# A change to a kernel

A Trainium2 kernel in raw Bass. Each change is traced through the code before it is run; then its result is given, and at the end why.

## The inputs

From the reference program:

~~~python
D_MODEL = 1024
BATCH = 1
SEQ = 2048
DEPTH = 1
CHUNK = 64
RMS_EPS = 1e-6
GDN_HEADS = 8
GDN_DK = 128
GDN_DV = 128
GDN_CONV = 4
SWA_HEADS = 16
SWA_KV_HEADS = 2
SWA_HEAD_DIM = 64
SWA_WINDOW = 128
SWA_BAND_CHUNKS = SWA_WINDOW // CHUNK
REL_BUCKETS = 32
REL_MAX_DIST = 128
GDN_QK_W = GDN_HEADS * GDN_DK
GDN_V_W = GDN_HEADS * GDN_DV
GDN_CONV_CH = 2 * GDN_QK_W + GDN_V_W
SWA_Q_W = SWA_HEADS * SWA_HEAD_DIM
SWA_KV_W = SWA_KV_HEADS * SWA_HEAD_DIM
IN_SPLITS = (GDN_QK_W, GDN_QK_W, GDN_V_W, GDN_HEADS, GDN_HEADS, GDN_V_W,
             SWA_Q_W, SWA_KV_W, SWA_KV_W, SWA_Q_W, D_MODEL, D_MODEL)
D_IN = sum(IN_SPLITS)
SPLIT_POINTS = tuple(int(v) for v in np.cumsum(IN_SPLITS)[:-1])
kernel_name = "hybrid_gdn_swa_sink_gated_merge"
_drawn_inputs = setup_inputs
def setup_inputs(seed: int = 0) -> dict:
    key = jax.random.key(seed)
    ks = jax.random.split(key, 14)
    f32 = jnp.float32
    nrm = jax.random.normal
    x = nrm(ks[0], (BATCH, SEQ, D_MODEL), f32)
    norm_w = 1.0 + 0.02 * nrm(ks[1], (DEPTH, D_MODEL), f32)
    w_in = nrm(ks[2], (DEPTH, D_MODEL, D_IN), f32) * D_MODEL ** -0.5
    conv_w = nrm(ks[3], (DEPTH, GDN_CONV, GDN_CONV_CH), f32) * GDN_CONV ** -0.5
    a_log = jnp.log(jax.random.uniform(ks[4], (DEPTH, GDN_HEADS), f32, minval=1.0, maxval=16.0))
    dt = jnp.exp(jax.random.uniform(ks[5], (DEPTH, GDN_HEADS), f32,
                                    minval=math.log(1e-3), maxval=math.log(1e-1)))
    dt_bias = dt + jnp.log(-jnp.expm1(-dt))
    gdn_norm_w = 1.0 + 0.02 * nrm(ks[6], (DEPTH, GDN_DV), f32)
    attn_sinks = nrm(ks[7], (DEPTH, SWA_HEADS), f32)
    w_o_a = nrm(ks[8], (DEPTH, GDN_V_W, D_MODEL), f32) * GDN_V_W ** -0.5
    w_o_b = nrm(ks[9], (DEPTH, SWA_Q_W, D_MODEL), f32) * SWA_Q_W ** -0.5
    w_out = nrm(ks[10], (DEPTH, D_MODEL, D_MODEL), f32) * D_MODEL ** -0.5
    rel_bias = 0.5 * nrm(ks[11], (REL_BUCKETS, SWA_HEADS), f32)
    final_norm_w = 1.0 + 0.02 * nrm(ks[12], (D_MODEL,), f32)
    return {"x": x, "norm_w": norm_w, "w_in": w_in, "conv_w": conv_w, "a_log": a_log,
            "dt_bias": dt_bias, "gdn_norm_w": gdn_norm_w, "attn_sinks": attn_sinks,
            "w_o_a": w_o_a, "w_o_b": w_o_b, "w_out": w_out, "rel_bias": rel_bias,
            "final_norm_w": final_norm_w}
def setup_inputs(seed=0):
    import zlib
    import numpy as np
    out = dict(_drawn_inputs(seed))
    spreads = {}
    factors = {'norm_w': 4.999, 'gdn_norm_w': 8.0, 'attn_sinks': 8.0, 'final_norm_w': 2.887}
    for name, (base, spread) in spreads.items():
        noise = np.random.default_rng([zlib.crc32(name.encode()), seed]).standard_normal(out[name].shape)
        drawn = base * np.exp(spread * noise) if base else spread * noise
        out[name] = __import__('jax').numpy.asarray(drawn.astype(out[name].dtype))
    for name, factor in factors.items():
        out[name] = (out[name] * factor).astype(out[name].dtype)
    return out
~~~

## The kernel

This version passes the check below. Parts that the changes do not touch are left out, as marked.

~~~python
from contextlib import ExitStack
import numpy as np
import concourse.bass as bass
from concourse import mybir
P = 128
D = 1024
KT = D // P
SEQ = 2048
TB = 512
NB = SEQ // TB
NT = TB // P
H = 8
# ... lines 13 to 17 left out
EPS = 1e-6
# ... lines 19 to 23 left out
OUT_TILES = 8
# ... lines 25 to 32 left out
IDENT, UPTO, AFTER, NEGSTRICT, ONES = range(5)
G, BETA, EGC, EGL, ETAIL = range(5)
class Chain:
    def __init__(self, eng, sem, base):
        self.eng, self.sem, self.base, self.k = eng, sem, base, 0
# ... lines 38 to 45 left out
def build_program(nc, x, w_tiles, norm_w, gdn_norm_w, decay_bias, step_const, bias, final_w, masks, out):
    with ExitStack() as ctx:
        def sb(name, shape, dt=F32):
            return ctx.enter_context(nc.sbuf_tensor(name, shape, dt))
        def sem(name, n=None):
            if n is None:
                return ctx.enter_context(nc.semaphore(name))
            return [ctx.enter_context(nc.semaphore(f"{name}{i}")) for i in range(n)]
        hT_hi = sb("hT_hi", [P, KT, TB], F32R)
        hT_lo = sb("hT_lo", [P, KT, TB], F32R)
        oa_hi = sb("oa_hi", [P, H, TB], F32R)
        oa_lo = sb("oa_lo", [P, H, TB], F32R)
# ... lines 58 to 77 left out
        mk = sb("mk", [P, 5, P])
        fw = sb("fw", [P, D])
        bias_sb = sb("bias_sb", [P, 2, 2, P])
        stc = sb("stc", [P, 2, 3 * CONV + 1])
        nw = sb("nw", [P, KT])
# ... lines 83 to 86 left out
        pa = sb("pa", [P, 6, NT, H])
        sc_all = sb("sc_all", [P, 5, NT, H])
# ... lines 89 to 94 stand in the diff
        qo = sb("qo", [P, 2, NT])
        rqo = sb("rqo", [P, 2, NT])
# ... lines 97 to 110 left out
        x_sb = area1[:, :].rearrange("p (t c) -> p t c", t=NT)
        merged = area1[:, :].rearrange("p (c t) -> p c t", c=KT)
# ... lines 113 to 131 left out
        y_out = area2[:, 0:8 * TB].rearrange("p (t c) -> p t c", t=NT)
        junk2 = area2[:, 8 * TB:10 * TB]
        h32 = [scratch(10), scratch(11)]
# ... lines 135 to 139 left out
        bank = [ctx.enter_context(nc.psum_tensor(f"bank{i}", [P, TB], F32)) for i in range(8)]
# ... lines 141 to 149 left out
        z_read = sem("z_read", 2)
        x_landed = sem("x_landed")
        x_ssq = sem("x_ssq")
        x_mean = sem("x_mean")
        x_rstd = sem("x_rstd")
        x_normed = sem("x_normed")
        xt_done = sem("xt_done", 2)
        h32_ready = sem("h32_ready", 2)
        h_hi = sem("h_hi", 2)
        h_lo = sem("h_lo", 2)
# ... lines 160 to 168 left out
        g_ready = sem("g_ready")
        cums = sem("cums")
# ... lines 171 to 173 left out
        zraw_free = sem("zraw_free")
        tanh_z = sem("tanh_z", 5)
        silu_ready = sem("silu_ready", 3)
        head_dve_done = sem("head_dve_done")
# ... lines 178 to 215 left out
        ot_done = sem("ot_done")
# ... lines 217 to 223 left out
        pv_read = sem("pv_read", 2)
        merged_ready = sem("merged_ready")
# ... lines 226 to 231 stand in the diff
        y_rstd = sem("y_rstd")
        y_ready2 = sem("y_final")
        y_stored = sem("y_stored")
# ... lines 235 to 239 left out
        def _(sp):
            for s in range(2):
                sp.dma_start(w_raw[:, s, :], w_tiles[s]).then_inc(w_landed[s], 16)
            with sp.Fori(0, NB) as b:
                with sp.Fori(0, PAIRS) as u:
                    used = sp.snap(b * PAIRS + u + 1)
                    for s in range(2):
                        sp.wait_ge(hi_ready[s], used)
                        sp.wait_ge(lo_ready[s], used)
                        sp.dma_start(w_raw[:, s, :], w_tiles[bass.ds(u * 2 + (2 + s), 1)].rearrange("o p n -> p (o n)")
                                     ).then_inc(w_landed[s], 16)
        @block.gpsimd
        def _(pool):
            pool.memset(kb[:, :], 0.0).then_inc(zeroed, 1)
            pool.memset(vb[:, :], 0.0).then_inc(zeroed, 1)
            pool.memset(qbd[:, :, :, :], 0.0).then_inc(zeroed, 1)
# ... lines 256 to 263 stand in the diff
                pool.wait_ge(hi_ready[s], n)
                pool.tensor_tensor(w_lo[:, s, :], w_raw[:, s, :], w_hi[:, s, :].bitcast(F32),
                                   ALU.subtract).then_inc(lo_ready[s], 1)
            def power(dst, src, n, src_ready, value, ready):
                pool.wait_ge(src_ready, value)
# ... lines 269 to 278 stand in the diff
                for k in range(HEAD_TILES):
                    low_part(k % 2, u0 + (k // 2 + 2))
                def decays(par, n1):
# ... lines 282 to 287 stand in the diff
                        tiles = iter(())
                    else:
                        tiles = iter([(k % 2, k // 2 + 2) for k in range(HEAD_TILES)])
                    def low(n):
                        for _ in range(n):
# ... lines 293 to 297 left out
                    pool.tensor_tensor(dec_n, dec, mk[:, NEGSTRICT:NEGSTRICT + 1, :].to_broadcast([P, NT, P]),
                                       ALU.mult).then_inc(decn_ready, 1)
# ... lines 300 to 316 left out
                with pool.Fori(0, H) as c:
                    u = pool.snap(b * PAIRS + c * (GATE_TILES // 2) + (PRO_TILES + H * HEAD_TILES) // 2)
                    for k in range(GATE_TILES):
# ... lines 320 to 326 stand in the diff
            act.dma_start(fw[:, :], final_w).then_inc(const_in, 16)
            act.dma_start(nw[:, :], norm_w).then_inc(const_in, 16)
# ... lines 329 to 331 left out
            def high_part(s, n, n16):
                act.wait_ge(w_landed[s], n16)
                act.activation(w_hi[:, s, :], w_raw[:, s, :], ACT.Copy).then_inc(hi_ready[s], 1)
# ... lines 335 to 337 left out
            for s in range(2):
                high_part(s, 1, 16)
# ... lines 340 to 360 stand in the diff
                    product(k, ub, ub16)
                    act.activation(dst[:, CH:CH + TB], bank[k][:, :], ACT.Copy).then_inc(z_read[k], 1)
                product(0, ub + 1, ub16 + 16)
                act.activation(ba_t, bank[0][:, :], ACT.Copy).then_inc(z_read[0], 1)
                product(1, ub + 1, ub16 + 16)
                act.activation(st4[:, 0:1], bank[1][:, 0:1], ACT.Copy).then_inc(z_read[1], 1)
                for v in range(2):
                    act.wait_ge(vwin_t[v], b1)
                    act.activation(vwin[:, v * NT:(v + 1) * NT, :], bch(2 + v), ACT.Copy).then_inc(vwin_ready, 1)
                act.wait_ge(pre_exp, b1)
                ch.inc(act.activation(pa[:, 2, :, :], ba[:, :, 0:H], ACT.Exp, scale=-1.0))
                act.activation(pa[:, 3, :, :], pa[:, 1, :, :], ACT.Exp).then_inc(exps, 1)
                act.wait_ge(sp_in, b1)
                act.activation(pa[:, 1, :, :], pa[:, 4, :, :], ACT.Ln).then_inc(lns, 1)
                act.wait_ge(cums, b1)
                act.activation(sc_all[:, EGC:ETAIL + 1, :, :].rearrange("p q t h -> p (q t h)"),
                               bank[5][:, 0:3 * NT * H], ACT.Exp).then_inc(ecums, 1)
                assert ch.k == ACT_PRO
                def project(par, n1, hh, u, u16, v):
                    act.wait_ge(head_dve_done, n1)
                    act.wait_ge(ot_done, n1)
# ... lines 382 to 385 left out
                    def conv_exp(i):
                        act.wait_ge(conv_ready[i], n1)
                        act.activation(ez[i % 2], qkv[:, par, i, :], ACT.Tanh, scale=0.5).then_inc(tanh_z[i], 1)
                    def conv_in(i):
                        product(i % 2, u + i // 2, u16 + (i // 2) * 16)
                        act.activation(zraw[:, i, CONV - 1:], bank[i % 2][:, :], ACT.Copy).then_inc(z_read[i % 2], 1)
                    act.wait_ge(zraw_free, n1)
                    conv_in(0)
                    yield
                    act.wait_ge(z_read[1], v)
# ... lines 396 to 399 left out
                    act.wait_ge(z_read[0], v)
# ... lines 401 to 407 left out
                    act.activation(qbd[DH:P, par, :, CH:P], zq[DH:P], ACT.Copy, scale=DH ** -0.5).then_inc(z_read[1], 1)
# ... lines 409 to 412 left out
                    for i in (3, 4):
# ... lines 414 to 416 left out
                        act.activation(ez[i % 2], bank[slot][:, :], ACT.Tanh, scale=0.5).then_inc(tanh_z[i], 1)
                        yield
                def head(par, n1, fill):
# ... lines 420 to 422 left out
                    def squares(dst, src, ready, i, junk):
                        act.wait_ge(tr_done[i], n1)
                        for t in range(NT):
                            ins = act.activation(junk[:, t, :], src[:, t, :], ACT.Square,
                                                 accum_out=dst[:, t:t + 1])
# ... lines 428 to 432 left out
                    def p_copy(l):
                        act.wait_ge(p_done, n7 + (l + 1))
                        act.activation(p_sb[l % 2], bch(5), ACT.Copy).then_inc(p_ready, 1)
                    def pt_copy(l):
# ... lines 437 to 439 left out
                        act.activation(pt_sb[l % 2], bch(6), ACT.Copy).then_inc(pt_ready, 1)
# ... lines 441 to 457 left out
                    def softmax_exp(g):
                        act.wait_ge(nmx_ready[g], n1)
                        for t in range(NT):
                            act.activation(lg[:, t, :], lg[:, t, :], ACT.Exp, bias=nmx[:, t:t + 1],
                                           accum_out=psum_row[:, t:t + 1])
                        act.activation(esink[:, :], nmx[:, :], ACT.Exp, bias=sink).then_inc(exp_ready[g], 1)
                    def probs_copy(g):
                        act.wait_ge(prt_done[g], n1)
                        act.activation(pts, bch(4), ACT.Copy).then_inc(pts_ready[g], 1)
                    p_copy(3)
                    pt_copy(3)
# ... lines 469 to 480 stand in the diff
                        act.activation(o1_sb[:, t % 2, :], bank[2][:, 0:P], ACT.Copy, scale=sc[:, EGC, t:t + 1]
                                       ).then_inc(o1_ready, 1)
                        act.wait_ge(y_done, n4 + (t + 1))
                        act.activation(y_sb[:, t % 2, :], bank[5][:, 0:P], ACT.Copy).then_inc(y_ready, 1)
                    def square_o(t):
                        act.wait_ge(o_ready, n4 + (t + 1))
                        ins = act.activation(tt_sb[1][:, t, :], o_sb[:, t, :], ACT.Square, accum_out=sso[:, t:t + 1])
# ... lines 488 to 499 stand in the diff
                    fill(9)
                def prepare(par, n1, hh):
                    u = act.snap(b * PAIRS + hh * (HEAD_TILES // 2) + (PRO_TILES // 2 + 1))
                    v = act.snap(b * EVACS + hh * (HEAD_TILES // 2) + (PRO_TILES // 2 + 1))
                    return project(par, n1, hh, u, act.snap(u * 16), v)
                def pair(first, h0, last):
                    for par in range(2):
                        n1 = act.snap(first + (par + 1))
                        gen = iter(()) if last and par else prepare(1 - par, act.snap(n1 + 1), act.snap(h0 + (par + 1)))
                        def fill(n):
                            for _ in range(n):
                                next(gen, None)
# ... lines 512 to 517 left out
                with act.Fori(0, KT) as c:
# ... lines 519 to 522 left out
                    act.wait_ge(z_read[1], v)
                    act.activation(ga, bank[0][:, :], ACT.Tanh, scale=0.5).then_inc(z_read[0], 1)
                    product(1, u, u16)
                    product(0, u + 1, u16 + 16)
                    act.activation(gb, bank[0][:, :], ACT.Tanh, scale=0.5).then_inc(z_read[0], 1)
                    product(1, u + 1, u16 + 16)
# ... lines 529 to 540 stand in the diff
            act.wait_ge(y_stored, NB * 16 + 1)
        @block.vector
        def _(dve):
            dve.wait_ge(const_in, 16 * 6)
            dve.wait_ge(zeroed, 6)
            dve.wait_ge(const_ready, 1)
            def copy(dst, src):
# ... lines 548 to 571 stand in the diff
                y = pa[:, 0, :, :]
                ch.link(dve.tensor_tensor(y, ba[:, :, H:2 * H], db[:, 1:2, :].to_broadcast([P, NT, H]), ALU.add))
                ch.link(dve.tensor_scalar(pa[:, 1, :, :], y, -1.0, None, ALU.mult))
                dve.tensor_tensor(pa[:, 1, :, :], pa[:, 1, :, :], y, ALU.min).then_inc(pre_exp, 1)
                dve.wait_ge(exps, b1)
                e, w = pa[:, 3, :, :], pa[:, 4, :, :]
                dve.tensor_scalar(w, e, 1.0, None, ALU.add).then_inc(sp_in, 1)
                dve.wait_ge(sp_in, b1)
# ... lines 580 to 587 left out
                dve.wait_ge(lns, b1)
                ch.link(dve.tensor_tensor(y, y, pa[:, 1, :, :], ALU.add))
                dve.tensor_tensor(sc_all[:, G, :, :], y, nea[:, None, :].to_broadcast([P, NT, H]), ALU.mult).then_inc(g_ready, 1)
                assert ch.k == DVE_PRO, ch.k
                def project(par, n1, hh, v):
                    ch = Chain(dve, dve_proj, dve.snap((n1 - 1) * DVE_PROJ))
                    def silu(i, z, dst, ready):
                        dve.wait_ge(tanh_z[i], n1)
                        dve.scalar_tensor_tensor(dst, ez[i % 2], 1.0, z, ALU.add, ALU.mult).then_inc(ready, 1)
                        yield
                    dve.wait_ge(head_dve_done, n1)
                    dve.wait_ge(ot_done, n1)
                    dve.wait_ge(ecums, b1)
# ... lines 601 to 604 left out
                    for i in range(3):
                        dve.wait_ge(z_read[i % 2], v + i // 2)
# ... lines 607 to 619 left out
                        if i == 2:
                            copy(hist[:, bass.ds(hh, 1), :, :].rearrange("p o i n -> p (o i) n"), zraw[:, :, TB:TB + CONV - 1]
                                 ).then_inc(zraw_free, 1)
                            dve.wait_ge(zraw_free, n1 + 1)
# ... lines 624 to 629 left out
                def head(par, n1, hh, fill):
# ... lines 631 to 634 left out
                    copy(s_cur[:, 0, :], s_all[:, bass.ds(hh, 1), :].rearrange("p o c -> p (o c)")).then_inc(s0_ready, 1)
# ... lines 636 to 638 left out
                    dve.tensor_scalar(ssk[:, :], ssq[:, 1, :], 4 * EPS, None, ALU.add).then_inc(ssk_ready, 1)
# ... lines 640 to 645 left out
                    dve.tensor_tensor(bj[:, :], rk2[:, :], sc[:, BETA, :], ALU.mult).then_inc(b_ready, 1)
                    dve.wait_ge(b_ready, n1)
                    dve.tensor_tensor(ksc[:, :], bj[:, :], sc[:, ETAIL, :], ALU.mult).then_inc(ksc_ready, 1)
# ... lines 649 to 665 left out
                    def add_tt(l):
                        dve.wait_ge(tt_ready, n7 + l)
                        dve.wait_ge(tt_done, n6 + l)
                        dve.tensor_tensor(tt_sb[l % 2], bch(7), tt_sb[(l - 1) % 2], ALU.add).then_inc(tt_ready, 1)
                    sink = stc[:, par, 3 * CONV:3 * CONV + 1]
                    def logits(g):
                        dve.wait_ge(lg_done[g], n1)
                        if g:
                            dve.wait_ge(prt_done[0], n1)
                            ch.inc(dve.tensor_tensor(lg, bch(3), bias_sb[:, par, 1:2, :].to_broadcast([P, NT, P]), ALU.add))
                        else:
                            dve.wait_ge(attn_ready, n1)
                            ch.inc(dve.tensor_tensor(lg[:, 0, :], bank[3][:, 0:P], bias_sb[:, par, 0, :], ALU.add))
                            ch.inc(dve.tensor_tensor(lg[:, 1:NT, :], bch(3)[:, 1:NT, :],
                                                     bias_sb[:, par, 1:2, :].to_broadcast([P, NT - 1, P]), ALU.add))
                        ch.sync()
                        ch.link(dve.tensor_reduce(mx[:, :], lg, AX, ALU.max))
                        dve.tensor_scalar(nmx[:, :], mx[:, :], sink, -1.0, ALU.max, ALU.mult).then_inc(nmx_ready[g], 1)
                    def quotient(g):
                        dve.wait_ge(exp_ready[g], n1)
                        ch.link(dve.tensor_tensor(den[:, :], psum_row[:, :], esink[:, :], ALU.add))
                        ch.link(dve.reciprocal(rden[:, :], den[:, :]))
                        dve.tensor_tensor(lg, lg, rden[:, :, None].to_broadcast([P, NT, P]), ALU.mult).then_inc(prob_ready[g], 1)
                    def gated(g):
                        dve.wait_ge(z_read[1], vz)
                        dve.wait_ge(pv_done[g], n1)
                        part = slice(g * NT * CH, (g + 1) * NT * CH)
                        for lo, hi in ((0, CH), (CH, P)):
                            zg = zb[lo:hi, par, part].rearrange("p (u t) -> p u t", u=NT)
                            ins = dve.tensor_tensor(zg, bch(3)[lo:hi, :, lo:hi], zg, ALU.mult)
                        ins.then_inc(pv_read[g], 1)
                    fill(2)
                    add_tt(1)
                    logits(0)
                    add_tt(2)
                    fill(1)
                    add_tt(3)
# ... lines 703 to 720 stand in the diff
                                                 ALU.mult, ALU.add).then_inc(s_ready, 1)
                        dve.wait_ge(ay_done, n4 + (t + 1))
# ... lines 723 to 733 stand in the diff
                        if t < NT - 1:
                            fill(1 if t else 2)
                    dve.wait_ge(s_ready, n4 + NT)
                    ch.inc(copy(s_all[:, bass.ds(hh, 1), :].rearrange("p o c -> p (o c)"), s_cur[:, 0, :]))
# ... lines 738 to 744 stand in the diff
                    fill(1)
                    dve.wait_ge(ot_done, n1 + 2)
                    dve.wait_ge(z_read[0], vz)
                    zat = za[:, par, :]
                    ch.link(dve.scalar_tensor_tensor(zat, bank[4][:, :], gnw[:, 0:1], zat, ALU.mult, ALU.mult))
                    oah = oa_hi[:, bass.ds(hh, 1), :].rearrange("p o t -> p (o t)")
                    ch.link(dve.tensor_scalar(oah, zat, 1.0, None, ALU.mult))
                    dve.tensor_tensor(oa_lo[:, bass.ds(hh, 1), :].rearrange("p o t -> p (o t)"), zat, oah.bitcast(F32), ALU.subtract
                                      ).then_inc(head_dve_done, 1)
                    fill(99)
                    assert ch.k == DVE_HEAD, ch.k
                def prepare(par, n1, hh):
                    v = dve.snap(b * EVACS + hh * (HEAD_TILES // 2) + (PRO_TILES // 2 + 2))
                    return project(par, n1, hh, v)
                def pair(first, h0, last):
                    for par in range(2):
                        n1 = dve.snap(first + (par + 1))
                        gen = iter(()) if last and par else prepare(1 - par, dve.snap(n1 + 1), dve.snap(h0 + (par + 1)))
                        def fill(n):
                            for _ in range(n):
                                next(gen, None)
# ... lines 766 to 771 left out
                with dve.Fori(0, KT) as c:
                    v = dve.snap(b * EVACS + c * 2 + ((PRO_TILES + H * HEAD_TILES) // 2 + 2))
                    u = dve.snap(b * PAIRS + c * 2 + ((PRO_TILES + H * HEAD_TILES) // 2 + 1))
                    dve.wait_ge(z_read[0], v)
                    dve.wait_ge(merged_ready, b * KT + c + 1)
                    dve.wait_ge(gemm_done[1], u)
                    dve.scalar_tensor_tensor(ma, ga, 1.0, bank[1][:, :], ALU.add, ALU.mult).then_inc(z_read[1], 1)
                    dve.wait_ge(z_read[1], v)
                    dve.wait_ge(z_read[0], v + 1)
                    dve.wait_ge(gemm_done[1], u + 1)
                    dve.scalar_tensor_tensor(mb, gb, 1.0, bank[1][:, :], ALU.add, ALU.mult).then_inc(z_read[1], 1)
                    dve.wait_ge(z_read[1], v + 1)
# ... lines 784 to 804 stand in the diff
        def _(pe):
            def split_mm(dst, a_hi, a_lo, b_hi, b_lo, first, last):
                pe.matmul(dst, a_hi, b_hi, start=first, stop=False)
                pe.matmul(dst, a_hi, b_lo, start=False, stop=False)
                return pe.matmul(dst, a_lo, b_hi, start=False, stop=last)
            def gemm_steps(s, n, read, v_hi, v_lo):
                pe.wait_ge(hi_ready[s], n)
                pe.wait_ge(lo_ready[s], n)
                pe.wait_ge(z_read[s], read)
                for k in range(KT):
                    c = slice(k * P, (k + 1) * P)
                    last = split_mm(bank[s][:, :], w_hi[:, s, c], w_lo[:, s, c], v_hi[:, k, :], v_lo[:, k, :], k == 0, k == KT - 1)
                    if k == KT - 1:
                        last.then_inc(gemm_done[s], 1)
                    yield
            def gemm(s, n, read, v_hi, v_lo):
                for _ in gemm_steps(s, n, read, v_hi, v_lo):
                    pass
# ... lines 823 to 842 stand in the diff
                gemm(0, u, v, hT_hi, hT_lo)
                gemm(1, u, v, hT_hi, hT_lo)
                gemm(0, u + 1, v + 1, hT_hi, hT_lo)
                pe.wait_ge(hi_ready[1], u + 1)
# ... lines 847 to 852 stand in the diff
                        ins = pe.transpose(bank[2 + g][:, t * P:(t + 1) * P], vb[:, c:c + P], ident)
                    ins.then_inc(vwin_t[g], 1)
                pe.wait_ge(z_read[0], v + 2)
# ... lines 856 to 866 stand in the diff
                def head(par, n1, fill):
                    n4, n6, n7 = (pe.snap((n1 - 1) * i) for i in (NT, LEVELS, LEVELS + 1))
                    q, k, vv = (qkv[:, par, i, :] for i in range(3))
                    def transposes(i, src):
                        pe.wait_ge(silu_ready[i], n1)
                        for t in range(NT):
                            ins = pe.transpose(bch(2 + i)[:, t, :], src[:, t * P:(t + 1) * P], ident)
# ... lines 874 to 884 left out
                    pe.wait_ge(head_dve_done, n1 + 1)
# ... lines 886 to 905 left out
                    def logits(g):
                        if g:
                            pe.wait_ge(pv_read[0], n1)
                        else:
                            pe.wait_ge(kd_ready, n1)
                        for t in range(NT):
                            cc = g * NT + t
                            ins = pe.matmul(bch(3)[:, t, :], qbd[:, par, cc, :], kb[:, cc * CH:cc * CH + P], start=True, stop=True)
                        ins.then_inc(lg_done[g], 1)
                    def probs(g):
                        pe.wait_ge(prob_ready[g], n1)
                        pe.wait_ge(vr_ready if g == 0 else pts_ready[0], n1)
                        for t in range(NT):
                            ins = pe.transpose(bch(4)[:, t, :], lg[:, t, :], ident)
                        ins.then_inc(prt_done[g], 1)
                    def values(g):
                        pe.wait_ge(vwin_ready, b1 * 2)
                        pe.wait_ge(pts_ready[g], n1)
                        for t in range(NT):
                            ins = pe.matmul(bch(3)[:, t, :], vwin[:, g * NT + t, :], pts[:, t, :], start=True, stop=True)
                        ins.then_inc(pv_done[g], 1)
# ... lines 927 to 933 left out
                    fill(1)
                    square(2)
                    accumulate(1)
                    logits(0)
                    fill(1)
                    square(3)
                    accumulate(2)
# ... lines 941 to 957 stand in the diff
                    for t in range(NT):
                        c = slice(t * P, (t + 1) * P)
                        pe.wait_ge(s_ready if t else s0_ready, n4 + t if t else n1)
                        pe.matmul(bank[5][:, 0:P], k[:, c], s_cur[:, t % 2, :], start=True, stop=True).then_inc(ks_done, 1)
# ... lines 962 to 964 left out
                            pe.wait_ge(ssq_ready[0], n1)
                        pe.matmul(bank[2][:, 0:P], q[:, c], s_cur[:, t % 2, :], start=True, stop=True).then_inc(qs_done, 1)
# ... lines 967 to 973 stand in the diff
                        pe.matmul(bank[6][:, 0:P], kd[:, t, :], y_sb[:, t % 2, :], start=True, stop=True).then_inc(ds_done, 1)
# ... lines 975 to 981 stand in the diff
                    pe.wait_ge(o1_ready, n4 + NT)
                    pe.wait_ge(pv_read[1], n1)
                    pe.wait_ge(pts_ready[1], n1)
                    pe.wait_ge(on_ready, n1)
                    for t in range(NT):
                        ins = pe.transpose(bch(4)[:, t, :], o_sb[:, t, :], ident)
                    ins.then_inc(ot_done, 1)
                def prepare(hh):
                    uu = pe.snap(b * PAIRS + hh * (HEAD_TILES // 2) + (PRO_TILES // 2 + 1))
                    vv = pe.snap(b * EVACS + hh * (HEAD_TILES // 2) + (PRO_TILES // 2 + 1))
                    return project(uu, vv)
                def pair(first, h0, last):
                    for par in range(2):
                        n1 = pe.snap(first + (par + 1))
                        gen = iter(()) if last and par else prepare(h0 + (par + 1))
                        def fill(n):
# ... lines 998 to 1005 stand in the diff
                with pe.Fori(0, KT) as c:
                    uu = pe.snap(b * PAIRS + c * 2 + ((PRO_TILES + H * HEAD_TILES) // 2 + 1))
                    vv = pe.snap(b * EVACS + c * 2 + ((PRO_TILES + H * HEAD_TILES) // 2 + 1))
                    pe.wait_ge(head_dve_done, b1 * H + 2)
                    gemm(0, uu, vv, hT_hi, hT_lo)
                    gemm(1, uu, vv, oa_hi, oa_lo)
                    gemm(0, uu + 1, vv + 1, hT_hi, hT_lo)
                    gemm(1, uu + 1, vv + 1, ob_hi, ob_lo)
                for s in range(2):
                    pe.wait_ge(z_read[s], b1 * EVACS + 1)
                for n in range(2):
                    for q in range(NT):
                        s = q % 2
# ... lines 1019 to 1024 stand in the diff
                                pe.wait_ge(m_lo[k], b1)
                        for t in range(NT):
                            for kk in range(2):
# ... lines 1028 to 1038 stand in the diff
    n = np.abs(rel)
    exact = nb // 2
    large = exact + (np.log(np.maximum(n, 1) / exact) / np.log(dist / exact) * (nb - exact)).astype(np.int32)
    return ((rel > 0) * nb + np.where(n < exact, n, np.minimum(large, nb - 1))).astype(np.int32)
def kernel(x, norm_w, w_in, conv_w, a_log, dt_bias, gdn_norm_w, attn_sinks, w_o_a, w_o_b, w_out, rel_bias, final_norm_w):
# ... lines 1044 to 1046 left out
        np.asarray(a) for a in (x, norm_w, w_in, conv_w, a_log, dt_bias, gdn_norm_w, attn_sinks, w_o_a, w_o_b, w_out,
                                rel_bias, final_norm_w))
# ... lines 1049 to 1073 left out
    full = full.reshape(2, H, CH, P).transpose(1, 0, 2, 3).reshape(H, P, P)
    bias = np.empty((NB, H, P, 2, P), f32)
    bias[:, :, :, 0] = full
    bias[:, :, :, 1] = full
    bias[0, :, :, 0, 0:CH] = NEG
    bias = bias.reshape(NB * H, P, 2, P)
# ... lines 1080 to 1087 stand in the diff
        "decay_bias": np.broadcast_to(np.stack([a_log[0], dt_bias[0]])[None], (P, 2, H)),
        "step_const": step_const,
        "bias": bias,
        "final_w": np.broadcast_to(final_norm_w[None], (P, D)),
# ... lines 1092 to 1104 left out
~~~

## The check

Each version is built for the chip and then run in the instruction-level simulator with its race detector on. The run must end, and the outputs must be finite and agree with the reference within bounds. A version can fail by a data race, a semaphore race, a deadlock, NaN or inf, wrong values, a read of memory that it has not written, or a refusal by the build. The simulator fills memory that was never written with NaN and refuses most reads of bytes that still belong to an earlier tile.

## Change 1, to the kernel above

~~~diff
--- before.py
+++ after.py
@@ -89,6 +89,8 @@
         scs = sb("scs", [P, 2, 5, NT])
         half = sb("half", [P, 8])
         st4 = sb("st4", [P, 12])
+        spare = sb("spare", [P, 12])
+        sty = sb("sty", [P, 12])
         ssq = sb("ssq", [P, 2, NT])
         ssk = sb("ssk", [P, NT])
         rk = sb("rk", [P, NT])
@@ -226,6 +228,7 @@
         m_hi = sem("m_hi", KT)
         m_lo = sem("m_lo", KT)
         x2_landed = sem("x2_landed")
+        res_half = sem("res_half")
         res_ready = sem("res_ready")
         y_ssq = sem("y_ssq")
         y_mean = sem("y_mean")
@@ -256,8 +259,8 @@
             pool.memset(s_all[:, :, :], 0.0).then_inc(zeroed, 1)
             pool.memset(hist[:, :, :, :], 0.0).then_inc(zeroed, 1)
             pool.memset(half[:, :], -0.5).then_inc(zeroed, 1)
-            for i, s in enumerate((*z_read, zraw_free, head_dve_done, head_dve_done, ot_done, ot_done, merged_ready, y_stored)):
-                pool.memset(st4[:, i:i + 1], 0.0).then_inc(s, 1)
+            for i, s in enumerate((*z_read, zraw_free, head_dve_done, head_dve_done, ot_done, ot_done, merged_ready, y_stored, res_ready)):
+                pool.memset(spare[:, i:i + 1], 0.0).then_inc(s, 1)
             pool.wait_ge(zeroed, 6)
             pool.wait_ge(const_in, 16 * 6)
             def low_part(s, n):
@@ -269,10 +272,10 @@
                 pool.tensor_tensor(dst, src, half[:, 0:n], ALU.pow).then_inc(ready, 1)
             for s in range(2):
                 low_part(s, 1)
+            power(st4[:, 4:8], st4[:, 8:12], NT, x_mean, 1, x_rstd)
             with pool.Fori(0, NB) as b:
                 b1 = pool.snap(b + 1)
                 ub = pool.snap(b * PAIRS)
-                power(st4[:, 4:8], st4[:, 8:12], NT, x_mean, b1, x_rstd)
                 for k in range(PRO_TILES):
                     low_part(k % 2, ub + (k // 2 + 2))
                 u0 = pool.snap(b * PAIRS + PRO_TILES // 2)
@@ -282,6 +285,7 @@
                     pool.wait_ge(sc_ready, n1)
                     pool.tensor_tensor(g_up, mk[:, UPTO:UPTO + 1, :].to_broadcast([P, NT, P]),
                                        scs[:, par, G, :, None].to_broadcast([P, NT, P]), ALU.mult).then_inc(gup_ready, 1)
+                pool.wait_ge(y_stored, b * 16 + 1)
                 decays(0, pool.snap(b * H + 1))
                 def head(par, n1, u):
                     if u is None:
@@ -320,7 +324,9 @@
                         low_part(k % 2, u + (k // 2 + 2))
                 for k in range(OUT_TILES):
                     low_part(k % 2, ub + (PAIRS - OUT_TILES // 2 + k // 2 + 2))
-                power(st4[:, 4:8], st4[:, 8:12], NT, y_mean, b1, y_rstd)
+                    if k == 1:
+                        power(st4[:, 4:8], st4[:, 8:12], NT, x_mean, b1 + 1, x_rstd)
+                power(sty[:, 4:8], sty[:, 8:12], NT, y_mean, b1, y_rstd)
         @block.scalar
         def _(act):
             act.dma_start(mk[:, :, :], masks).then_inc(const_in, 16)
@@ -340,21 +346,26 @@
             act.wait_ge(const_in, 16 * 6)
             act.wait_ge(zeroed, 6)
             act.activation(nea[:, :], db[:, 0, :], ACT.Exp).then_inc(const_ready, 1)
+            def load_x(j):
+                act.dma_start(x_sb, x[bass.ds(j, 1)].rearrange("o p t c -> p (o t) c")).then_inc(x_landed, 16)
+            def square_x(j):
+                act.wait_ge(x_landed, (j + 1) * 16)
+                for t in range(NT):
+                    act.activation(junk2, x_sb[:, t, :], ACT.Square, accum_out=st4[:, t:t + 1]).then_inc(x_ssq, 1)
+                    act.wait_ge(x_ssq, j * NT + (t + 1))
+            def h_high(j, k):
+                r = k % 2
+                act.wait_ge(h32_ready[r], j * (KT // 2) + (k // 2 + 1))
+                act.activation(hT_hi[:, k, :], h32[r], ACT.Copy).then_inc(h_hi[r], 1)
+            load_x(0)
+            square_x(0)
+            for k in range(KT):
+                h_high(0, k)
             with act.Fori(0, NB) as b:
                 b1 = act.snap(b + 1)
                 ub = act.snap(b * PAIRS + 1)
                 ub16 = act.snap(b * (PAIRS * 16) + 16)
                 ch = Chain(act, act_pro, act.snap(b * ACT_PRO))
-                act.wait_ge(y_stored, b * 16 + 1)
-                act.dma_start(x_sb, x[bass.ds(b, 1)].rearrange("o p t c -> p (o t) c")).then_inc(x_landed, 16)
-                act.wait_ge(x_landed, b1 * 16)
-                for t in range(NT):
-                    act.activation(junk2, x_sb[:, t, :], ACT.Square, accum_out=st4[:, t:t + 1]).then_inc(x_ssq, 1)
-                    act.wait_ge(x_ssq, b * NT + (t + 1))
-                for k in range(KT):
-                    r = k % 2
-                    act.wait_ge(h32_ready[r], b * (KT // 2) + (k // 2 + 1))
-                    act.activation(hT_hi[:, k, :], h32[r], ACT.Copy).then_inc(h_hi[r], 1)
                 ch.inc(act.activation(kb[:, 0:CH], kb[:, TB:TB + CH], ACT.Copy))
                 ch.link(act.activation(vb[:, 0:CH], vb[:, TB:TB + CH], ACT.Copy))
                 for k, dst in enumerate((kb, vb)):
@@ -469,12 +480,11 @@
                     softmax_exp(0)
                     p_copy(4)
                     pt_copy(4)
-                    probs_copy(0)
-                    fill(1)
                     p_copy(5)
                     pt_copy(5)
+                    probs_copy(0)
+                    fill(1)
                     p_copy(6)
-                    softmax_exp(1)
                     fill(1)
                     def state(t):
                         act.wait_ge(qs_done, n4 + (t + 1))
@@ -488,12 +498,13 @@
                         if t == NT - 1:
                             ins.then_inc(sso_ready, 1)
                     state(0)
-                    probs_copy(1)
+                    softmax_exp(1)
                     state(1)
                     square_o(0)
-                    fill(2)
+                    probs_copy(1)
                     state(2)
                     square_o(1)
+                    fill(2)
                     state(3)
                     square_o(2)
                     square_o(3)
@@ -529,12 +540,21 @@
                 act.wait_ge(merged_ready, b1 * KT + 1)
                 act.dma_start(y_out, x[bass.ds(b, 1)].rearrange("o p t c -> p (o t) c")).then_inc(x2_landed, 16)
                 for k in range(KT):
-                    act.activation(hT_hi[:, k, :], merged[:, k, :], ACT.Copy, scale=0.5).then_inc(m_hi[k], 1)
+                    act.activation(oa_hi[:, k, :], merged[:, k, :], ACT.Copy, scale=0.5).then_inc(m_hi[k], 1)
+                act.wait_ge(m_hi[KT - 1], b1)
+                for k in range(KT):
+                    act.wait_ge(m_lo[k], b1)
+                load_x(b1)
                 for k in range(OUT_TILES):
                     product(k % 2, ub + (PAIRS - OUT_TILES // 2 + k // 2), ub16 + (PAIRS - OUT_TILES // 2 + k // 2) * 16)
-                act.wait_ge(res_ready, b1)
+                    if k == 1:
+                        square_x(b1)
+                    elif 3 <= k < OUT_TILES - 1:
+                        h_high(b1, 2 * k - 6)
+                        h_high(b1, 2 * k - 5)
+                act.wait_ge(res_ready, b1 + 1)
                 for t in range(NT):
-                    act.activation(junk2, y_out[:, t, :], ACT.Square, accum_out=st4[:, t:t + 1]).then_inc(y_ssq, 1)
+                    act.activation(junk2, y_out[:, t, :], ACT.Square, accum_out=sty[:, t:t + 1]).then_inc(y_ssq, 1)
                     act.wait_ge(y_ssq, b * NT + (t + 1))
                 act.wait_ge(y_ready2, b1)
                 act.dma_start(out[bass.ds(b, 1)].rearrange("o p t c -> p (o t) c"), y_out).then_inc(y_stored, 16)
@@ -548,24 +568,28 @@
                 return dve.tensor_scalar(dst, src, 1.0, None, ALU.mult)
             dve.tensor_scalar(nea[:, :], nea[:, :], -1.0, None, ALU.mult).then_inc(dve_init, 1)
             dve.wait_ge(dve_init, 1)
+            def norm_x(j):
+                dve.wait_ge(x_ssq, (j + 1) * NT)
+                dve.tensor_scalar(st4[:, 8:12], st4[:, 0:4], 1.0 / D, EPS, ALU.mult, ALU.add).then_inc(x_mean, 1)
+                dve.wait_ge(x_rstd, j + 1)
+                for t in range(NT):
+                    ins = dve.tensor_scalar(x_sb[:, t, :], x_sb[:, t, :], st4[:, 4 + t:5 + t], None, ALU.mult)
+                ins.then_inc(x_normed, 1)
+            def h_parts(j, k):
+                r = k % 2
+                kk = j * (KT // 2) + (k // 2 + 1)
+                dve.wait_ge(xt_done[r], kk)
+                if k >= 2:
+                    dve.wait_ge(h_lo[r], kk - 1)
+                dve.tensor_scalar(h32[r], bank[r][:, :], nw[:, k:k + 1], None, ALU.mult).then_inc(h32_ready[r], 1)
+                dve.wait_ge(h_hi[r], kk)
+                dve.tensor_tensor(hT_lo[:, k, :], h32[r], hT_hi[:, k, :].bitcast(F32), ALU.subtract).then_inc(h_lo[r], 1)
+            norm_x(0)
+            for k in range(KT):
+                h_parts(0, k)
             with dve.Fori(0, NB) as b:
                 b1 = dve.snap(b + 1)
                 ch = Chain(dve, dve_pro, dve.snap(b * DVE_PRO))
-                dve.wait_ge(x_ssq, b1 * NT)
-                dve.tensor_scalar(st4[:, 8:12], st4[:, 0:4], 1.0 / D, EPS, ALU.mult, ALU.add).then_inc(x_mean, 1)
-                dve.wait_ge(x_rstd, b1)
-                for t in range(NT):
-                    ins = dve.tensor_scalar(x_sb[:, t, :], x_sb[:, t, :], st4[:, 4 + t:5 + t], None, ALU.mult)
-                ins.then_inc(x_normed, 1)
-                for k in range(KT):
-                    r = k % 2
-                    kk = b * (KT // 2) + (k // 2 + 1)
-                    dve.wait_ge(xt_done[r], kk)
-                    if k >= 2:
-                        dve.wait_ge(h_lo[r], kk - 1)
-                    dve.tensor_scalar(h32[r], bank[r][:, :], nw[:, k:k + 1], None, ALU.mult).then_inc(h32_ready[r], 1)
-                    dve.wait_ge(h_hi[r], kk)
-                    dve.tensor_tensor(hT_lo[:, k, :], h32[r], hT_hi[:, k, :].bitcast(F32), ALU.subtract).then_inc(h_lo[r], 1)
                 dve.wait_ge(ba_done, b1)
                 ch.inc(dve.tensor_copy(ba[:, :, :], bch(4)[:, :, 0:2 * H]))
                 ch.sync()
@@ -703,18 +727,19 @@
                     quotient(0)
                     fill(1)
                     add_tt(4)
+                    add_tt(5)
                     gated(0)
-                    logits(1)
-                    fill(1)
-                    add_tt(5)
+                    fill(1)
                     add_tt(6)
-                    quotient(1)
                     dve.wait_ge(vr_ready, n1)
                     for t in range(NT):
                         dve.wait_ge(ks_done, n4 + (t + 1))
                         dve.scalar_tensor_tensor(r_sb[:, :], bank[5][:, 0:P], negc[:, t:t + 1], vr[:, t, :], ALU.mult, ALU.add
                                                  ).then_inc(r_ready, 1)
-                        fill(1)
+                        if t == 0:
+                            logits(1)
+                        else:
+                            fill(1)
                         dve.wait_ge(s_ready if t else s0_ready, n4 + t if t else n1)
                         dve.wait_ge(ds_done, n4 + (t + 1))
                         dve.scalar_tensor_tensor(s_cur[:, (t + 1) % 2, :], s_cur[:, t % 2, :], sc[:, EGL, t:t + 1], bank[6][:, 0:P],
@@ -723,11 +748,13 @@
                         dve.wait_ge(o1_ready, n4 + (t + 1))
                         dve.tensor_tensor(o_sb[:, t, :], bank[7][:, 0:P], o1_sb[:, t % 2, :], ALU.add).then_inc(o_ready, 1)
                         if t == 0:
+                            quotient(1)
+                        elif t == 1:
                             gated(1)
                             dve.wait_ge(pv_read[1], n1)
                             obh = ob_hi[:, bass.ds(hh, 1), :].rearrange("p o t -> p (o t)")
                             ch.inc(dve.tensor_scalar(obh, zb[:, par, :], 0.5, None, ALU.mult))
-                        elif t == 1:
+                        elif t == 2:
                             ch.sync()
                             ch.inc(dve.scalar_tensor_tensor(ob_lo[:, bass.ds(hh, 1), :].rearrange("p o t -> p (o t)"), zb[:, par, :], 0.5,
                                                             obh.bitcast(F32), ALU.mult, ALU.subtract))
@@ -738,7 +765,7 @@
                     dve.wait_ge(sso_ready, n1)
                     ch.link(dve.tensor_tensor(qo[:, 1, :], sso[:, :], iq2[:, :], ALU.mult))
                     dve.tensor_scalar(qo[:, 1, :], qo[:, 1, :], 1.0 / (P * P), EPS, ALU.mult, ALU.add).then_inc(qo_ready, 1)
-                    fill(1)
+                    fill(2)
                     dve.wait_ge(rqo_ready, n1)
                     ch.link(dve.scalar_tensor_tensor(fo[:, :], rqo[:, 0, :], 0.5 * float(P) ** -0.5, rqo[:, 1, :], ALU.mult, ALU.mult))
                     dve.tensor_tensor(o_sb, o_sb, fo[:, :, None].to_broadcast([P, NT, P]), ALU.mult).then_inc(on_ready, 1)
@@ -784,21 +811,25 @@
                     dve.tensor_tensor(merged[:, bass.ds(c, 1), :].rearrange("p o t -> p (o t)"), ma, mb, ALU.add).then_inc(merged_ready, 1)
                 for k in range(KT):
                     dve.wait_ge(m_hi[k], b1)
-                    dve.scalar_tensor_tensor(hT_lo[:, k, :], merged[:, k, :], 0.5, hT_hi[:, k, :].bitcast(F32), ALU.mult, ALU.subtract
+                    dve.scalar_tensor_tensor(oa_lo[:, k, :], merged[:, k, :], 0.5, oa_hi[:, k, :].bitcast(F32), ALU.mult, ALU.subtract
                                              ).then_inc(m_lo[k], 1)
+                norm_x(b1)
                 dve.wait_ge(x2_landed, b1 * 16)
                 for n in range(2):
+                    if n:
+                        for k in range(KT):
+                            h_parts(b1, k)
                     for s in range(2):
                         dve.wait_ge(gemm_done[s], b1 * PAIRS + (n - 1) * 2)
                     for t in range(NT):
                         half_row = y_out[:, t, n * TB:(n + 1) * TB]
                         ins = dve.tensor_tensor(half_row, bank[OUT_BANKS[n][t]][:, :], half_row, ALU.add)
-                ins.then_inc(res_ready, 1)
+                    ins.then_inc(res_ready if n else res_half, 1)
                 dve.wait_ge(y_ssq, b1 * NT)
-                dve.tensor_scalar(st4[:, 8:12], st4[:, 0:4], 1.0 / D, EPS, ALU.mult, ALU.add).then_inc(y_mean, 1)
+                dve.tensor_scalar(sty[:, 8:12], sty[:, 0:4], 1.0 / D, EPS, ALU.mult, ALU.add).then_inc(y_mean, 1)
                 dve.wait_ge(y_rstd, b1)
                 for t in range(NT):
-                    ins = dve.scalar_tensor_tensor(y_out[:, t, :], y_out[:, t, :], st4[:, 4 + t:5 + t], fw[:, :], ALU.mult, ALU.mult)
+                    ins = dve.scalar_tensor_tensor(y_out[:, t, :], y_out[:, t, :], sty[:, 4 + t:5 + t], fw[:, :], ALU.mult, ALU.mult)
                 ins.then_inc(y_ready2, 1)
                 dve.wait_ge(y_ready2, b1)
         @block.tensor
@@ -823,20 +854,20 @@
             pe.wait_ge(const_in, 16 * 6)
             pe.wait_ge(zeroed, 6)
             ident = mk[:, IDENT, :]
+            def transpose_x(j, k):
+                r = k % 2
+                if k >= 2:
+                    pe.wait_ge(h32_ready[r], j * (KT // 2) + k // 2)
+                for t in range(NT):
+                    ins = pe.transpose(bank[r][:, t * P:(t + 1) * P], x_sb[:, t, k * P:(k + 1) * P], ident)
+                ins.then_inc(xt_done[r], 1)
+            pe.wait_ge(x_normed, 1)
+            for k in range(KT):
+                transpose_x(0, k)
             with pe.Fori(0, NB) as b:
                 b1 = pe.snap(b + 1)
                 u = pe.snap(b * PAIRS + 1)
                 v = pe.snap(b * EVACS + 1)
-                pe.wait_ge(x_normed, b1)
-                for s in range(2):
-                    pe.wait_ge(z_read[s], v)
-                for k in range(KT):
-                    r = k % 2
-                    if k >= 2:
-                        pe.wait_ge(h32_ready[r], b * (KT // 2) + k // 2)
-                    for t in range(NT):
-                        ins = pe.transpose(bank[r][:, t * P:(t + 1) * P], x_sb[:, t, k * P:(k + 1) * P], ident)
-                    ins.then_inc(xt_done[r], 1)
                 for r in range(2):
                     pe.wait_ge(h_lo[r], b1 * (KT // 2))
                     pe.wait_ge(h_hi[r], b1 * (KT // 2))
@@ -847,6 +878,7 @@
                 pe.wait_ge(lo_ready[1], u + 1)
                 pe.wait_ge(z_read[1], v + 1)
                 pe.matmul(bank[1][:, :], w_hi[:, 1, 0:P], hT_hi[:, 0, :], start=True, stop=True).then_inc(gemm_done[1], 1)
+                pe.wait_ge(res_ready, b1)
                 for g in range(2):
                     for t in range(NT):
                         c = (g * NT + t) * CH
@@ -856,11 +888,12 @@
                 for t in range(NT):
                     ins = pe.transpose(bank[4][:, t * P:(t + 1) * P], ba_t[:, t * P:(t + 1) * P], ident)
                 ins.then_inc(ba_done, 1)
-                pe.wait_ge(g_ready, b1)
-                gs = sc_all[:, G, :, :].rearrange("p t h -> p (t h)")
-                for i, m in enumerate((UPTO, ONES, AFTER)):
-                    ins = pe.matmul(bank[5][:, i * NT * H:(i + 1) * NT * H], mk[:, m, :], gs, start=True, stop=True)
-                ins.then_inc(cums, 1)
+                def sum_decays():
+                    pe.wait_ge(g_ready, b1)
+                    gs = sc_all[:, G, :, :].rearrange("p t h -> p (t h)")
+                    for i, m in enumerate((UPTO, ONES, AFTER)):
+                        ins = pe.matmul(bank[5][:, i * NT * H:(i + 1) * NT * H], mk[:, m, :], gs, start=True, stop=True)
+                    ins.then_inc(cums, 1)
                 def project(u, v):
                     for k in range(HEAD_TILES):
                         yield from gemm_steps(k % 2, u + k // 2, v + k // 2, hT_hi, hT_lo)
@@ -941,17 +974,17 @@
                     fill(1)
                     square(4)
                     accumulate(3)
-                    probs(0)
                     fill(1)
                     square(5)
                     accumulate(4)
-                    values(0)
-                    fill(1)
-                    logits(1)
+                    probs(0)
+                    fill(1)
                     square(6)
                     accumulate(5)
+                    values(0)
                     fill(1)
                     accumulate(6)
+                    logits(1)
                     fill(1)
                     tt = tt_sb[LEVELS % 2]
                     pe.wait_ge(tt_ready, n7 + (LEVELS + 1))
@@ -967,7 +1000,7 @@
                         fill(2)
                         pe.wait_ge(r_ready, n4 + (t + 1))
                         pe.matmul(bank[5][:, 0:P], tt[:, t, :], r_sb[:, :], start=True, stop=True).then_inc(y_done, 1)
-                        if t == 0:
+                        if t == 1:
                             probs(1)
                         fill(1)
                         pe.wait_ge(y_ready, n4 + (t + 1))
@@ -975,7 +1008,7 @@
                         if t:
                             pe.wait_ge(o_ready, n4 + t)
                         pe.matmul(bank[7][:, 0:P], attn[:, t, :], y_sb[:, t % 2, :], start=True, stop=True).then_inc(ay_done, 1)
-                        if t == 0:
+                        if t == 1:
                             values(1)
                         fill(1)
                     fill(99)
@@ -998,8 +1031,9 @@
                             for _ in range(n):
                                 next(gen, None)
                         head(par, n1, fill)
-                for _ in prepare(0):
-                    pass
+                for i, _ in enumerate(prepare(0)):
+                    if i == 2 * KT - 2:
+                        sum_decays()
                 with pe.Fori(0, H // 2 - 1) as hp:
                     pair(b * H + hp * 2, hp * 2, False)
                 pair(b * H + (H - 2), H - 2, True)
@@ -1019,6 +1053,8 @@
                         un = u + (PAIRS - OUT_TILES // 2 + n * 2 + q // 2)
                         pe.wait_ge(hi_ready[s], un)
                         pe.wait_ge(lo_ready[s], un)
+                        if n and q == 0:
+                            pe.wait_ge(res_half, b1)
                         if n == 0:
                             for k in (2 * q, 2 * q + 1):
                                 pe.wait_ge(m_hi[k], b1)
@@ -1028,11 +1064,15 @@
                                 k = 2 * q + kk
                                 c = slice(t * P, (t + 1) * P)
                                 wc = slice(kk * TB, (kk + 1) * TB)
-                                ins = split_mm(bank[OUT_BANKS[n][t]][:, :], hT_hi[:, k, c], hT_lo[:, k, c],
+                                ins = split_mm(bank[OUT_BANKS[n][t]][:, :], oa_hi[:, k, c], oa_lo[:, k, c],
                                                w_hi[:, s, wc], w_lo[:, s, wc], k == 0, k == KT - 1)
                         ins.then_inc(gemm_done[s], 1)
-                pe.wait_ge(res_ready, b1)
-OUT_BANKS = ((2, 3, 4, 5), (6, 7, 0, 1))
+                        if n:
+                            if q == 0:
+                                pe.wait_ge(x_normed, b1 + 1)
+                            transpose_x(b1, 2 * q)
+                            transpose_x(b1, 2 * q + 1)
+OUT_BANKS = ((2, 3, 4, 5), (6, 7, 2, 3))
 def relative_buckets():
     nb, dist = 16, 128
     rel = np.arange(2 * CH)[None, :] - CH - np.arange(CH)[:, None]
@@ -1080,8 +1120,9 @@
     i = np.arange(P)
     masks = np.stack([np.eye(P), i[:, None] <= i[None, :], i[:, None] > i[None, :], -1.0 * (i[:, None] < i[None, :]),
                       np.ones((P, P))]).astype(f32).transpose(1, 0, 2)
+    xb = x[0].reshape(NB, NT, P, D).transpose(0, 2, 1, 3)
     ins = {
-        "x": x[0].reshape(NB, NT, P, D).transpose(0, 2, 1, 3),
+        "x": np.concatenate([xb, xb[:1]]),
         "w_tiles": w_tiles,
         "norm_w": norm_w[0].reshape(KT, P).T,
         "gdn_norm_w": gdn_norm_w[0][:, None],
~~~

### Trace

1. The diff in order.
 - SBUF `spare`, `sty` [P,12]; semaphore `res_half`.
 - Pool: ten init memsets now go to `spare`, with `res_ready` added. The x `power` moves before the loop and into out tile `k == 1`. `y_stored` is awaited before `decays(0)`. The y `power` uses `sty`.
 - ACT: `load_x`, `square_x` and `h_high` for block 0 come before the loop, and for block b+1 inside the out phase. Head order changes. Merged high parts go to `oa_hi`.
 - DVE: `norm_x` and `h_parts` are hoisted likewise. Head order changes. `oa_lo` replaces `hT_lo`, and `res_half` is incremented after n=0.
 - PE: `transpose_x` is hoisted. A `res_ready` wait precedes the vwin transposes. `sum_decays` moves into `prepare(0)`. Head order changes. `OUT_BANKS[1]` becomes (6,7,2,3).
 - Host: x gains a fifth block, a copy of the first.

2. New storage. `spare` takes columns 0 to 9 of 12 and is never read. The growth is 96 bytes per partition. `sty[:,0:4]` is written by ACT accumulations, `sty[:,8:12]` by DVE and `sty[:,4:8]` by Pool, each before its reader through `y_ssq`, `y_mean` and `y_rstd`.

3. `res_ready` counts. Pool gives 1, and DVE gives one per block at `n`=1. PE waits `b1`: 1 at b=0 and 4 at b=3. ACT waits `b1 + 1`: 2 at b=0 and 5 at b=3, which needs that block's DVE increment. DVE's increment for a block depends on PE having passed its own wait, so it cannot stand in for Pool's.

4. x indices. `load_x(b1)` reads x[1] to x[4], and the concatenated array has five blocks. `x_landed` waits are 16, 32, ..., 80. `x_rstd` waits are 1 to 5, and Pool supplies one before the loop and four inside it at `x_mean` = `b1 + 1`.

5. Does `load_x(b1)` overwrite `merged`, which shares area1? ACT waits `m_hi[KT - 1]` and every `m_lo[k]` at b1. Each `m_lo[k]` is DVE's last read of merged[k], and DVE itself waited `m_hi[k]`. The overlay is free by then.

6. May `hT_hi` and `hT_lo` be refilled during the out GEMM? That GEMM now reads `oa_hi` and `oa_lo`. The gate GEMMs that read hT and oa finished before `merged_ready` reached `b1 * KT + 1`, which ACT awaits. DVE's writes to `oa_lo` follow `m_hi[k]`. The next block's heads rewrite oa only after DVE's `gemm_done` waits for n=1.

7. Out phase by hand, b=0.
 - PE runs n=0 q=0,1 on prepared tiles. ACT products 0 and 1 free tiles 2 and 3, and `square_x(1)` follows.
 - Pool lows 0 and 1 precede its `power`, so q=2 and q=3 have both weight parts.
 - DVE `norm_x(1)` needs `x_ssq` 8 and `x_rstd` 2; both come without PE n=1.
 - DVE then adds banks 2 to 5 and raises `res_half` to 1. PE awaits this before n=1, q=0, which reuses banks 2 and 3.
 - After q=0, transposes 0 and 1 go to banks 0 and 1, whose last readers were closed by the `z_read` waits at `b1 * EVACS + 1`.

8. Can ACT's `h_high` stall the weights? The body of `product` is not printed; the prior order implies that it prepares the tile two ahead. At k=3 ACT prepares tile 5, then needs transposes 0 and 1, issued after tile 4. At k=4 it prepares tile 6, then needs transposes 2 and 3, after tile 5. At k=5 it prepares tile 7, then needs 4 and 5, after tile 6. At k=6 it needs 6 and 7, after tile 7. Every need is already enabled, and the indices 2k-6 and 2k-5 cover 0 to 7 exactly. DVE runs all `h_parts` before adding n=1; PE needs no n=1 residual in that span.

9. Could n=1 matmuls collide with DVE in a bank? n=1 writes 6, 7, 2, 3; meanwhile DVE reads 0 and 1 in `h_parts`. The PSUM page of the Trainium skill makes two engines in one bank and quadrant an error, so reuse matters. Banks 0 and 1 alternate under `xt_done` and `h32_ready`. In the next block the vwin transposes of banks 2 and 3 stand behind `res_ready`, and later uses of 4 to 7 follow that wait on PE. The prologue GEMMs on 0 and 1 follow `h_lo` at `b1 * (KT // 2)`.

10. st4 reuse. The prologue's dummy `st4[:, 0:1]` copy follows `h32_ready`, which follows `norm_x`, so the old sums are consumed. `square_x(b1)` later rewrites all four columns. Pool's init memsets no longer touch st4.

11. `sum_decays` at i=14. Steps 0 to 7 are tile 0, 8 to 15 tile 1. ACT blocks on `cums` before its project. Tiles 0 and 1 need only prologue evacuations, and Pool's four prologue lows reach `ub + 3`, which is their pair number. Tile 2 would need ACT's project, and the sums come earlier. `g_ready` needs `ba_done`, already issued. Bank 5 is apart from the open group in bank 1.

12. Head order. PE issues square(5) before probs(0), matching ACT's p_copy(5) before `probs_copy(0)`; square(6) precedes values(0), while ACT copies p(6) after `probs_copy(0)`. `quotient(0)` precedes add_tt(4). `gated(0)` releases `logits(1)` on PE through `pv_read[0]`, and add_tt(6) follows accumulate(6).
 In the t loop: DVE logits(1) at t=0, ACT `softmax_exp(1)` after `state(0)`, DVE `quotient(1)` after o(0), PE probs(1) at t=1, ACT `probs_copy(1)` after `square_o(0)`, PE values(1) at the end of t=1, DVE `gated(1)` after o(1). Each producer stands before its consumer's blocking point. `ob_lo` at t=2 follows `ch.sync()`.

13. Fills. DVE has one fill fewer through t=0 and one more near the end. ACT's fill(2) moves behind `state(2)`, so DVE must take its fills through t=1 without those ACT steps. The project yields between conv_in(0) and the z tiles are partly left out, so this cannot be counted fully.

14. The removed ACT wait on `y_stored`. Formerly it ordered every next-block write to area2 after the store from `y_out`. Now only Pool awaits it, `b * 16 + 1`, before `decays(0)`. Do ACT or DVE write area2 columns 0 to 8*TB earlier, say through `ez`, `ba_t` or the squares' `junk`? Their placement is in left-out lines 113 to 131 and 135 to 139. Pool's own scratch is covered; the rest is unseen, and no printed line shows an overlap. The store itself follows `y_ready2`.

15. Weighing. No printed line gives a failure. The riskiest printed access is n=1's reuse of banks 2 and 3, closed by `pe.wait_ge(res_half, b1)`. Residual doubt sits in the narrower `y_stored` coverage (a data race) and in the shifted fills (a deadlock). The forecast is a pass.

Verdict before the run: it passes the check (chance of passing: 70 in 100).

### Result

The version passed the check.

## Why change 1 passed

A near version failed with a data race:

~~~text
RaceCondition: Single-core race (core 0)
WRITE(st4) without proper synchronization with prior op WRITE(st4) which is Pool instruction #11, but this WRITE is only synchronized with Pool instructions through #10.
Prior Instruction I-102 :  PL Memset out=[dt.float32@st4_set:[[12, 128], [1, 1]]] mode=Const constant=0  update:S[z_read0]++1
Current Instruction I-354 : ACT Activation wait:S[x_landed]>=16 out=[dt.float32@area2_set+4096:[[7680, 128], [1, 1024]], dt.float32@st4_set:[[12, 128], [1, 1]]] in=[dt.float32@area1_set:[[4096, 128], [1, 1024]], 0, 1, 0] func=ActivationFunctionType.Square  update:S[x_ssq]++1
~~~

From that version to this one:

~~~diff
--- before.py
+++ after.py
@@ -90,4 +90,5 @@
         half = sb("half", [P, 8])
         st4 = sb("st4", [P, 12])
+        spare = sb("spare", [P, 12])
         sty = sb("sty", [P, 12])
         ssq = sb("ssq", [P, 2, NT])
@@ -260,5 +261,5 @@
             pool.memset(half[:, :], -0.5).then_inc(zeroed, 1)
             for i, s in enumerate((*z_read, zraw_free, head_dve_done, head_dve_done, ot_done, ot_done, merged_ready, y_stored, res_ready)):
-                pool.memset(st4[:, i:i + 1], 0.0).then_inc(s, 1)
+                pool.memset(spare[:, i:i + 1], 0.0).then_inc(s, 1)
             pool.wait_ge(zeroed, 6)
             pool.wait_ge(const_in, 16 * 6)
~~~

The easiest place to break was the scratch that Pool's start-up memsets write. Each of those memsets exists to give a semaphore a starting increment (`head_dve_done` and `ot_done` get two each); their zeros are not needed.

In the earlier kernel they wrote `st4`, and ACT's first Square into `st4` stood behind `act.wait_ge(y_stored, b * 16 + 1)`. At b=0 that waits for the memset that increments `y_stored`, the last of nine in Pool's order, so all nine were finished.

The change moves `square_x(0)` ahead of the loop and drops that wait. What remains is `act.wait_ge(zeroed, 6)`, which covers only the earlier memsets, and waits such as `const_in` and `x_landed`, which concern DMAs.

The near version kept the memsets on `st4`. The message names the pair: the Pool Memset that updates `z_read0`, instruction #11, against the ACT Square on `st4`, which is ordered only through #10. Both write column 0, and nothing orders them.

Here `pool.memset(spare[:, i:i + 1], 0.0)` sends all ten memsets to bytes that no printed line reads or writes otherwise. The removed wait therefore has nothing left to protect at start-up. The deciding rule is the checker's, as its message states it: two writes by different engines to the same bytes need proper synchronization between them.

The trace in hindsight. The forecast was right. Step 10 holds the deciding fact, "Pool's init memsets no longer touch st4", but does not say that the removed `y_stored` wait had ordered them before ACT's squares. Step 14 looks at that wait only for area2, and step 15 ranks banks 2 and 3 as the main risk.

Step 14 is too wide in "Now only Pool awaits it": ACT still has `act.wait_ge(y_stored, NB * 16 + 1)` after the loop. 

Steps 8, 13 and 14 rested on left-out lines: the body of `product`, the project's yields and the area2 layout. The pass settles, for the simulator, the shifted fills (no deadlock) and the narrower `y_stored` cover (no race). Neither is settled for the chip: not run.

To carry over. When work is hoisted ahead of a loop and a wait there is removed, list every earlier access that the wait ordered, including dummy writes made only to increment semaphores, and check that the hoisted code touches none of those bytes unless another wait orders it after that access.
